# A change to a kernel

A Trainium2 kernel in raw Bass. Each change is traced through the code before it is run; then its result is given, and at the end why.

## The inputs

From the reference program:

~~~python
D_MODEL = 1024
BATCH = 1
SEQ = 256
DEPTH = 2
HEAD_DIM = 64
EPS = 1e-6
A_HEADS = 4
A_PATTERNS = ((128, 1), (512, 4), (2048, 16))
A_BLOCK = 128
ROPE_THETA = 500000.0
ROPE_DIM = HEAD_DIM // 4
R_HEADS = 4
R_QK_DIM = 64
R_V_DIM = 128
R_CHUNK = 128
R_ROPE_THETA = 10000.0
S_CHANNELS = 256
S_GROUP = 16
S_GROUPS = S_CHANNELS // S_GROUP
S_STATE = 64
A_WIDTH = A_HEADS * HEAD_DIM
R_WIDTH = R_HEADS * R_V_DIM
MIX_WIDTH = A_WIDTH + R_WIDTH + S_CHANNELS
IN_SPLITS = (A_WIDTH, A_WIDTH, A_WIDTH, R_HEADS * R_QK_DIM, R_HEADS * R_QK_DIM, R_WIDTH, R_WIDTH, S_CHANNELS)
IN_COLS = sum(IN_SPLITS)
D_FF = 2816
N_EXPERTS = 8
TOP_K = 2
D_FF_EXPERT = 3584
kernel_name = "hybrid_dilated_retention_s5_moe_block"
_drawn_inputs = setup_inputs
def setup_inputs(seed: int = 0) -> dict:
    key = jax.random.key(seed)
    ks = iter(jax.random.split(key, 32))
    f32 = jnp.float32
    L = DEPTH
    NE = (DEPTH + 1) // 2
    NO = DEPTH // 2
    G, P = S_GROUPS, S_STATE
    def nrm(shape, scale):
        return jax.random.normal(next(ks), shape, f32) * scale
    return {
        "x": nrm((BATCH, SEQ, D_MODEL), 1.0),
        "norm1_g": 1.0 + nrm((L, D_MODEL), 0.02),
        "w_in": nrm((L, D_MODEL, IN_COLS), D_MODEL ** -0.5),
        "q_norm_g": 1.0 + nrm((L, HEAD_DIM), 0.02),
        "k_norm_g": 1.0 + nrm((L, HEAD_DIM), 0.02),
        "ret_gn_g": 1.0 + nrm((L, R_WIDTH), 0.02),
        "ssm_a_re": -0.5 + nrm((L, G, P), 0.01),
        "ssm_a_im": jnp.pi * jnp.arange(P, dtype=f32)[None, None, :] + nrm((L, G, P), 0.01),
        "ssm_b_re": nrm((L, G, P, S_GROUP), (2 * S_GROUP) ** -0.5),
        "ssm_b_im": nrm((L, G, P, S_GROUP), (2 * S_GROUP) ** -0.5),
        "ssm_c_re": nrm((L, G, S_GROUP, P), 0.5),
        "ssm_c_im": nrm((L, G, S_GROUP, P), 0.5),
        "ssm_d": nrm((L, S_CHANNELS), 0.5),
        "ssm_log_dt": jax.random.uniform(next(ks), (L, G), f32, math.log(1e-3), math.log(1e-1)),
        "ssm_glu_w": nrm((L, S_CHANNELS, S_CHANNELS), S_CHANNELS ** -0.5),
        "ssm_glu_b": nrm((L, S_CHANNELS), 0.01),
        "w_out": nrm((L, MIX_WIDTH, D_MODEL), MIX_WIDTH ** -0.5),
        "norm2_g": 1.0 + nrm((L, D_MODEL), 0.02),
        "ffn_w_gate": nrm((NE, D_MODEL, D_FF), D_MODEL ** -0.5),
        "ffn_w_up": nrm((NE, D_MODEL, D_FF), D_MODEL ** -0.5),
        "ffn_w_down": nrm((NE, D_FF, D_MODEL), D_FF ** -0.5),
        "moe_router": nrm((NO, D_MODEL, N_EXPERTS), D_MODEL ** -0.5),
        "moe_w_gate": nrm((NO, N_EXPERTS, D_MODEL, D_FF_EXPERT), D_MODEL ** -0.5),
        "moe_w_up": nrm((NO, N_EXPERTS, D_MODEL, D_FF_EXPERT), D_MODEL ** -0.5),
        "moe_w_down": nrm((NO, N_EXPERTS, D_FF_EXPERT, D_MODEL), D_FF_EXPERT ** -0.5),
    }
def setup_inputs(seed=0):
    import zlib
    import numpy as np
    out = dict(_drawn_inputs(seed))
    spreads = {}
    factors = {'q_norm_g': 8.0, 'k_norm_g': 8.0, 'ssm_a_re': 39.228, 'ssm_glu_b': 22.123}
    for name, (base, spread) in spreads.items():
        noise = np.random.default_rng([zlib.crc32(name.encode()), seed]).standard_normal(out[name].shape)
        drawn = base * np.exp(spread * noise) if base else spread * noise
        out[name] = jnp.asarray(drawn.astype(out[name].dtype))
    for name, factor in factors.items():
        out[name] = (out[name] * factor).astype(out[name].dtype)
    return out
~~~

## The kernel

This version passes the check below. Parts that the changes do not touch are left out, as marked.

~~~python
from contextlib import ExitStack
import numpy as np
# ... lines 3 to 8 stand in the diff
AX_X = mybir.AxisListType.X
P = 128
SEQ, D = 256, 1024
NT = SEQ // P
KC = D // P
HD = 64
HEADS = 4
RV = 128
GROUPS, GC, STATES = 16, 16, 64
CH = 8
NCH = SEQ // CH
EPS = 1e-6
BLK = 512
PROJ = 2304
NE = 8
# ... lines 24 to 31 left out
NCONST = _at
# ... lines 33 to 39 left out
NPAR = _at
def constants():
# ... lines 42 to 53 left out
    for nm, theta, rot in (("A", 500000.0, 16), ("R", 10000.0, 64)):
        half = rot // 2
# ... lines 56 to 68 left out
    put("decay", np.stack([np.concatenate([dT[h, 0:P, :], dT[h, P:, P:]], 1) for h in range(HEADS)], 1))
    put("sg", np.stack([np.where(p < 64, -1, 1), np.where(p < 64, 1, -1)], 1))
    put("rev", np.tile(np.arange(NE, 0, -1), (P, 1)))
# ... lines 72 to 79 left out
    return mixer(0), mixer(1)
def trunk(nc, a, out):
    x, w_in, w_out = a["x"], a["w_in"], a["w_out"]
    w_gate, w_up, w_down = a["ffn_w_gate"], a["ffn_w_up"], a["ffn_w_down"]
    m_gate, m_up, m_down = a["moe_w_gate"], a["moe_w_up"], a["moe_w_down"]
    FU = w_gate.shape[2] // 256
    MU = m_gate.shape[3] // BLK
# ... lines 87 to 94 stand in the diff
    BASE = [0, MIX + FFN_TILES]
    gu_at = lambda u: MIX + 2 if u == 0 else MIX + 3 * u + 1
    d_at = lambda u: MIX + 3 * u + (5 if u < FU - 1 else 3)
    mgu_at = lambda u: 4 if u == 0 else 6 * u + 2
    md_at = lambda u: 6 * u + (10 if u < MU - 1 else 6)
    with ExitStack() as ctx:
        def sem(name):
            return ctx.enter_context(nc.semaphore(name))
# ... lines 103 to 187 stand in the diff
            v = cst[:, o:o + n]
            if len(shape) > 1:
                names = "abcd"[:len(shape)]
                v = v.rearrange(f"p ({' '.join(names)}) -> p {' '.join(names)}",
                                **{k: s for k, s in zip(names, shape)})
            return v
        def R(l, name, *shape):
            o, n = PO[name]
            v = par[:, l, o:o + n]
            if len(shape) > 1:
                names = "abcd"[:len(shape)]
                v = v.rearrange(f"p ({' '.join(names)}) -> p {' '.join(names)}",
                                **{k: s for k, s in zip(names, shape)})
            return v
        ident = C("ident")
        x_in, cst_in, par_in, router_in = sem("x_in"), sem("cst_in"), sem("par_in"), sem("router_in")
        tile_in = [sem(f"tile_in{s}") for s in range(RA)]
        tile_used = sem("tile_used")
        mtile_in = [sem(f"mtile_in{s}") for s in range(RM)]
        mtile_used = sem("mtile_used")
        ss_ready, rstd_ready, xs_ready = sem("ss_ready"), sem("rstd_ready"), sem("xs_ready")
        nT_ps, xnT_ready = sem("nT_ps"), sem("xnT_ready")
        proj_ready, u_ready = sem("proj_ready"), sem("u_ready")
        u_out, u_in = sem("u_out"), sem("u_in")
        sincos_arg, trig_ready, poles_ready, prep_ready = (
            sem("sincos_arg"), sem("trig_ready"), sem("poles_ready"), sem("prep_ready"))
        prepT_ps, prepT_ev, K_raw, K_ready, toep_in = (
            sem("prepT_ps"), sem("prepT_ev"), sem("K_raw"), sem("K_ready"), sem("toep_in"))
        x_ps, x_sb, scan_ready, hs_ready, y_ps = (
            sem("x_ps"), sem("x_sb"), sem("scan_ready"), sem("hs_ready"), sem("y_ps"))
        perm_ps, gelu_ready, y_out, z_in = sem("perm_ps"), sem("gelu_ready"), sem("y_out"), sem("z_in")
        glu_ps, sgm_ready, mixS_ready = sem("glu_ps"), sem("sgm_ready"), sem("mixS_ready")
        sq_ready, ssq_ready, rq_ready = sem("sq_ready"), sem("ssq_ready"), sem("rq_ready")
        qk_ready, qr_ready, qkT_ps, qkT_ready = sem("qk_ready"), sem("qr_ready"), sem("qkT_ps"), sem("qkT_ready")
        s_ps, s_masked, negm_ready, exp_ready, p_ready = (
            sem("s_ps"), sem("s_masked"), sem("negm_ready"), sem("exp_ready"), sem("p_ready"))
        pT_ps, PT_ready, att_ps = sem("pT_ps"), sem("PT_ready"), sem("att_ps")
        rs_ps, AT_ready, ry_ps = sem("rs_ps"), sem("AT_ready"), sem("ry_ps")
        var_ready, rvar_ready, mixed_ready = sem("var_ready"), sem("rvar_ready"), sem("mixed_ready")
        mT_ps, mixT_ready, h1_ready = sem("mT_ps"), sem("mixT_ready"), sem("h1_ready")
        sil_ready, hT_ready, h2_ready = sem("sil_ready"), sem("hT_ready"), sem("h2_ready")
        lg_ps, lgm_ready, lge_ready, mask_ready, pos_ps, hot_ready, flag_ready = (
# ... lines 230 to 238 stand in the diff
        block = ctx.enter_context(nc.Block())
        class Steps:
            def __init__(self, eng, s):
                self.eng, self.s, self.n = eng, s, 0
            def add(self, ins):
                ins.then_inc(self.s, 1)
                self.n += 1
# ... lines 246 to 251 left out
        def _(sp):
            sp.dma_start(h[:, :, :], x[0].rearrange("(t p) d -> p t d", p=P)).then_inc(x_in, 16)
            sp.dma_start(cst, a["consts"]).then_inc(cst_in, 16)
            sp.dma_start(par[:, :, :], a["params"]).then_inc(par_in, 16)
            sp.dma_start(router, a["router"]).then_inc(router_in, 16)
            def tile(k, dst_shape, src):
                if k >= RA:
                    sp.wait_ge(tile_used, k - RA + 1)
                v = ringA[k % RA].rearrange("p (c n) -> p c n", c=dst_shape)
                sp.dma_start(v, src).then_inc(tile_in[k % RA], 16)
# ... lines 262 to 272 left out
            k0 = MIX
            tile(k0, KC, rows(w_gate[0], 0, KC, 0, 256))
            tile(k0 + 1, KC, rows(w_up[0], 0, KC, 0, 256))
            with sp.Fori(0, PAIRS) as i:
                for j in range(2):
                    for m, w in ((0, w_gate), (1, w_up), (2, w_down)):
                        kk = k0 + 2 + 3 * j + m
                        sp.wait_ge(tile_used, i * 6 + (kk - RA + 1))
# ... lines 281 to 285 left out
                        sp.dma_start(v, src).then_inc(tile_in[kk % RA], 16)
            tile(k0 + FFN_TILES - 1, 2, w_down[0].rearrange("(u c p) n -> u p c n", c=2, p=P)[FU - 1])
            mixer_tiles(1)
            def mtile(m, e):
                if m < 4:
                    kind, u, half = "gu"[m // 2], 0, m % 2
                elif m >= ET - 2:
                    kind, u, half = "d", MU - 1, m % 2
                else:
                    r = (m - 4) % 6
                    u = (m - 4) // 6 + 1
                    kind, half = "gud"[r // 2], r % 2
                    if kind == "d":
                        u -= 1
                if kind == "d":
                    r0 = (4 * u + 2 * half) * P
# ... lines 302 to 304 left out
                return 4, w[0][e, half * 4 * P:(half + 1) * 4 * P, u * BLK:(u + 1) * BLK].rearrange(
                    "(c p) n -> p c n", p=P)
            def mload(m, e):
                c, src = mtile(m, e)
                sp.dma_start(ringM[m % RM].rearrange("p (c n) -> p c n", c=c), src).then_inc(mtile_in[m % RM], 16)
            def expert_pass(ps):
                used0 = ps * NE * ET
                for m in range(RM):
                    if ps == 0 and m < RA:
                        last = max(k for k in range(BASE[1] + MIX) if k % RA == m)
                        sp.wait_ge(tile_used, last + 1)
# ... lines 316 to 330 stand in the diff
            more = sp.value_load(flag[0:1, 0:1], min_val=0, max_val=1)
            with sp.If(more > 0):
                expert_pass(1)
            sp.wait_ge(out_ready, 1)
            sp.dma_start(out[0].rearrange("(t p) d -> p t d", p=P), h[:, :, :]).then_inc(out_done, 16)
            sp.wait_ge(out_done, 16)
        def s5_setup(l, eng, lk):
            def tt(o, x0, x1, op):
                lk.add(eng.tensor_tensor(o, x0, x1, op))
            def ts(o, x0, s1, s2=None, o0=ALU.mult, o1=None):
                lk.add(eng.tensor_scalar(o, x0, s1, s2, o0, o1) if o1 is not None
                       else eng.tensor_scalar(o, x0, s1, None, o0))
            sg, sg2 = C("sg")[:, 0:1], C("sg")[:, 1:2]
            S = lambda n: pv[:, n, :]
            mag, sn, cs, rden = S(0), S(1), S(2), S(3)
            nr, f1, f2, f3, f4, fre, fim, fs, fns = (S(n) for n in range(9, 18))
            are, aim = R(l, "are"), R(l, "aim")
# ... lines 348 to 425 left out
        def _(pool):
# ... lines 427 to 512 left out
        def _(act):
# ... lines 514 to 535 left out
            def blk(l, b):
                idx = {4: 0, 0: 1, 1: 2, 2: 3, 3: 4}[b]
                act.wait_ge(tile_used, BASE[l] + 2 * (idx + 1))
                for t in range(NT):
                    bank = {4: 4, 0: 0, 1: 2, 2: 4, 3: 0}[b] + t
                    if b == 4:
                        s.activation(proj[:, t, 2048:2304], PB[bank][:, 0:256], ACT.Silu).then_inc(proj_ready, 1)
                    elif b == 3:
                        s.activation(proj[:, t, 1536:1792], PB[bank][:, 0:256], ACT.Copy).then_inc(proj_ready, 1)
                        s.activation(proj[:, t, 1792:2048], PB[bank][:, 256:512], ACT.Silu).then_inc(proj_ready, 1)
                    else:
                        s.activation(proj[:, t, b * BLK:(b + 1) * BLK], PB[bank], ACT.Copy).then_inc(proj_ready, 1)
            norm(0)
            trig(0)
            for l in range(2):
# ... lines 551 to 557 left out
                s.activation(xs[:, :, 0:512], proj[:, :, 0:512], ACT.Square).then_inc(sq_ready, 1)
                blk(l, 1)
                for q in range(4):
                    act.wait_ge(prepT_ps, 8 * l + q + 1)
                    s.activation(Wl[:, 4 * q:4 * q + 4, :].rearrange("p a b -> p (a b)"), PB[6 + q % 2],
                                 ACT.Copy).then_inc(prepT_ev, 1)
                for q in range(4):
                    act.wait_ge(prepT_ps, 8 * l + 4 + q + 1)
                    s.activation(Kall[0:GC, 4 * q:4 * q + 4, :, :].rearrange("p g a b -> p (g a b)"),
                                 PB[6 + q % 2][0:GC, :], ACT.Copy).then_inc(K_raw, 1)
                blk(l, 2)
                for q in range(2):
                    act.wait_ge(qkT_ps, 4 * l + q + 1)
                    s.activation(qkT[:, 2 * q:2 * q + 2, :].rearrange("p a b -> p (a b)"), PB[2 + q],
                                 ACT.Copy).then_inc(qkT_ready, 1)
                blk(l, 3)
                for t in range(NT):
                    for hh in range(HEADS):
# ... lines 576 to 578 left out
                        s.activation(E[:, hh, c0:c1], E[:, hh, c0:c1], ACT.Exp,
                                     bias=st[:, 88 + 4 * t + hh:89 + 4 * t + hh]).then_inc(exp_ready, 1)
                for q in range(2):
                    act.wait_ge(qkT_ps, 4 * l + 2 + q + 1)
                    s.activation(qkT[:, 4 + 2 * q:6 + 2 * q, :].rearrange("p a b -> p (a b)"), PB[4 + q],
                                 ACT.Copy).then_inc(qkT_ready, 1)
                act.wait_ge(y_ps, l + 1)
                s.activation(G.rearrange("p a b -> p (a b)"), PB[7], ACT.Gelu_apprx_tanh).then_inc(gelu_ready, 1)
                for hh in range(HEADS):
                    act.wait_ge(pT_ps, 4 * l + hh + 1)
                    s.activation(PT[:, hh, :], PB[2 + hh % 2][:, 0:384], ACT.Copy).then_inc(PT_ready, 1)
                for j in range(2):
                    act.wait_ge(glu_ps, l + 1)
                    s.activation(sgm[:, j, :, :].rearrange("p a b -> p (a b)"), PB[6][:, 256 * j:256 * j + 256],
                                 ACT.Sigmoid, bias=R(l, "glub")[:, j:j + 1]).then_inc(sgm_ready, 1)
                for c in range(6):
                    act.wait_ge(mT_ps, 3 * l + c // 2 + 1)
                    src = PB[c // 2][:, 256 * (c % 2):256 * (c % 2) + 256]
                    if c < 2:
                        s.activation(xnT[:, c, :], src, ACT.Copy).then_inc(mixT_ready, 1)
                    else:
                        s.activation(xnT[:, c, :], src, ACT.Copy,
                                     scale=R(l, "gn")[:, c - 2:c - 1]).then_inc(mixT_ready, 1)
                act.wait_ge(h1_ready, 4 * (l + 1))
                norm(2 * l + 1)
                if l == 0:
                    trig(1)
                    def silu(used, p):
                        act.wait_ge(tile_used, used)
                        s.activation(fsil[p], PB[p], ACT.Silu).then_inc(sil_ready, 1)
                    silu(gu_at(0), 0)
                    silu(gu_at(1), 1)
                    with act.Fori(0, PAIRS - 1) as i:
                        for j in range(2):
                            act.wait_ge(hT_ready, i * 2 + (j + 1))
                            silu(i * 6 + gu_at(j + 2), j)
                    act.wait_ge(hT_ready, FU - 2)
                    silu(gu_at(FU - 1), 0)
# ... lines 617 to 652 stand in the diff
            with act.If(more > 0):
                expert_pass(1)
        @block.vector
        def _(dve):
            lk = Steps(dve, dve_step)
            v = nc.vector
            dve.wait_ge(par_in, 16)
# ... lines 660 to 663 left out
            for l in range(2):
                PR = 12 * l
                for f in range(2):
# ... lines 667 to 669 left out
                    v.tensor_copy(uTr[:, f, :, :].rearrange("p s k -> p k s"),
                                  PB[6 + f][:, 0:256].rearrange("p (k s) -> p k s", s=CH)).then_inc(u_ready, 1)
# ... lines 672 to 685 left out
                def rope(col, half, cos, sin, tmp, done, val):
                    n = 8 * half
                    for t in range(NT):
# ... lines 689 to 700 left out
                        v.tensor_tensor(x1, q[0], q[1], ALU.subtract).then_inc(done, 1)
                        v.tensor_tensor(x2, q[2], q[3], ALU.add).then_inc(done, 1)
                        dve.wait_ge(done, val + 2 * t + 2)
# ... lines 704 to 707 left out
                v.tensor_copy(flat(xsb), PB[6]).then_inc(x_sb, 1)
# ... lines 709 to 714 left out
                if l:
                    dve.wait_ge(y_out, 16 * CH * l)
                v.tensor_tensor_scan(flat(G), flat(mg), flat(t1), 0.0, ALU.mult, ALU.add).then_inc(scan_ready, 1)
# ... lines 718 to 725 left out
                v.tensor_tensor(Hs[:, :, 1:NCH + 1], t1, t2, ALU.subtract).then_inc(hs_ready, 1)
                for hh in range(HEADS):
                    dve.wait_ge(s_ps, 4 * l + hh + 1)
                    if hh == 0:
                        dve.wait_ge(toep_in, 16 * CH * (l + 1))
# ... lines 731 to 796 left out
                if l == 0:
                    def product(val, p):
                        dve.wait_ge(sil_ready, val)
                        v.tensor_tensor(fhT[p].rearrange("p a b -> p (a b)"), fsil[p], PB[2 + p],
                                        ALU.mult).then_inc(hT_ready, 1)
# ... lines 802 to 823 left out
            v.tensor_tensor(lg, PB[4][:, 0:16].rearrange("p (t e) -> p t e", t=NT), e8(S2(0)),
                            ALU.subtract).then_inc(lgm_ready, 1)
# ... lines 826 to 857 left out
            v.tensor_scalar(flag[:, 0:1], S2(11)[:, 0:1], float(P), None, ALU.is_gt).then_inc(flag_ready, 1)
            v.memset(PH[:, :, NE, :], 0.0).then_inc(first_y, 1)
            def expert_pass(ps):
                if ps:
                    lk.link(v.tensor_scalar(slot, slot, -float(P), None, ALU.add))
                for e in range(NE):
                    for t in range(NT):
                        v.tensor_scalar(PH[:, t, e, :], C("iota"), slot[:, t, e:e + 1], None,
                                        ALU.is_equal).then_inc(hot_ready, 1)
                        v.tensor_scalar(PG[:, t, e, :], C("iota"), slot[:, t, e:e + 1], gate[:, t, e:e + 1],
                                        ALU.is_equal, ALU.mult).then_inc(hot_ready, 1)
# ... lines 869 to 908 stand in the diff
            with dve.If(more > 0):
                expert_pass(1)
            v.memset(rt[:, 0:16], 0.0).then_inc(out_ready, 1)
        @block.tensor
        def _(pe):
            m = nc.tensor.matmul
            tr = nc.tensor.transpose
            pe.wait_ge(cst_in, 16)
            def norm_turn(n):
                for q in range(4):
                    for c in range(2):
                        for t in range(NT):
                            if q == 0 and c == 0:
                                pe.wait_ge(xs_ready, NT * n + t + 1)
                            kc = 2 * q + c
                            last = tr(PB[q][:, 256 * c + 128 * t:256 * c + 128 * t + 128],
                                      xs[:, t, kc * P:(kc + 1) * P], ident)
                    last.then_inc(nT_ps, 1)
            def arrived(k):
                pe.wait_ge(tile_in[k % RA], 16 * (k // RA + 1))
            def block_of(l, b, idx):
                b0 = {4: 4, 0: 0, 1: 2, 2: 4, 3: 0}[b]
                for kh in range(2):
# ... lines 932 to 934 left out
                    for c in range(4):
                        kc = 4 * kh + c
                        if idx == 0:
                            pe.wait_ge(xnT_ready, KC * 2 * l + kc + 1)
# ... lines 939 to 950 left out
            for l in range(2):
# ... lines 952 to 975 left out
                pe.wait_ge(u_in, 16 * CH * (l + 1))
# ... lines 977 to 1088 left out
                if l == 0:
# ... lines 1090 to 1092 left out
                    def gate_up(kk, i, p, first):
                        for which in range(2):
                            w = turns_in(kk + which, i).rearrange("p (c n) -> p c n", c=KC)
                            for j in range(2):
                                for kc in range(KC):
                                    if first and which == 0 and j == 0:
                                        pe.wait_ge(xnT_ready, KC + max(kc + 1, 2))
                                    last = m(PB[2 * which + p][:, 256 * j:256 * j + 256],
                                             w[:, kc, P * j:P * (j + 1)], xnT[:, kc, :],
                                             start=kc == 0, stop=kc == KC - 1)
                            last.then_inc(tile_used, 1)
                    def down(kk, i, p, first, final):
                        w = turns_in(kk, i).rearrange("p (c n) -> p c n", c=2)
                        for j in range(2):
                            for t in range(NT):
                                for n in range(2):
                                    last = m(PB[4 + 2 * n + t], fhT[p][:, j, t * P:(t + 1) * P],
                                             w[:, j, n * BLK:(n + 1) * BLK], start=first and j == 0,
                                             stop=final and j == 1, skip_group_check=True)
                        last.then_inc(tile_used, 1)
# ... lines 1113 to 1129 left out
            for t in range(NT):
                for kc in range(KC):
                    if t == 0:
                        pe.wait_ge(xnT_ready, 3 * KC + kc + 1)
# ... lines 1134 to 1143 left out
            def expert_pass(ps):
                G0 = (NE + 1) * ps
                def gather(e):
                    for half in range(2):
                        for c in range(4):
                            kc = 4 * half + c
                            for t in range(NT):
                                hot = (PH[:, t, e, :] if isinstance(e, int)
                                       else PH[:, t, bass.ds(e, 1), :].rearrange("p a b -> p (a b)"))
                                last = m(PB[1 + 2 * half][:, 128 * c:128 * c + 128], xs[:, t, kc * P:(kc + 1) * P],
                                         hot, start=t == 0, stop=t == NT - 1)
                        last.then_inc(xg_ps, 1)
                def scatter(q):
                    t, n = q // 2, q % 2
                    m(PB[7], PTcur[:, t * P:(t + 1) * P], yb[:, n * BLK:(n + 1) * BLK],
                      start=True, stop=True).then_inc(sc_ps, 1)
                pe.wait_ge(first_y, 1)
                pe.wait_ge(hot_ready, 32 * ps + 4)
                gather(0)
                pe.wait_ge(hot_ready, 32 * ps + 32)
                for e in range(NE):
                    for t in range(NT):
                        c0 = 256 * (e % 2) + 128 * t
                        last = tr(PB[4 + e // 2][:, c0:c0 + 128], PG[:, t, e, :], ident)
                    if e % 2:
                        last.then_inc(gT_ps, 1)
                pe.wait_ge(PTg_ready, 4 * (ps + 1))
# ... lines 1171 to 1192 stand in the diff
                            last = tr(PB[6][:, 128 * k:128 * k + 128], mh[:, u % 2, 128 * k:128 * k + 128], ident)
# ... lines 1194 to 1221 stand in the diff
                    down(MU - 1)
                pe.wait_ge(yA_ready, NE + G0 + 1)
                pe.wait_ge(yD_ready, 2 * (NE + G0 + 1))
                for q in range(4):
                    if q:
# ... lines 1227 to 1234 stand in the diff
            with pe.If(more > 0):
                expert_pass(1)
_WEIGHTS = ["x", "w_in", "w_out", "ffn_w_gate", "ffn_w_up", "ffn_w_down", "moe_w_gate", "moe_w_up", "moe_w_down"]
def small_params(i):
    def cols(v):
        return v.reshape(-1, P).T
    def both(a, b):
# ... lines 1242 to 1245 left out
    for l in range(2):
        br, bi = (i[n][l].transpose(1, 0, 2).reshape(STATES, -1) for n in ("ssm_b_re", "ssm_b_im"))
        cr, ci = (i[n][l].transpose(2, 0, 1).reshape(STATES, -1) for n in ("ssm_c_re", "ssm_c_im"))
        skip = np.zeros((P, GROUPS, GC), np.float32)
        for c in range(GC):
            skip[c, :, c] = i["ssm_d"][l].reshape(GROUPS, GC)[:, c]
# ... lines 1252 to 1258 left out
    return np.ascontiguousarray(np.stack(layers, 1), dtype=np.float32)
# ... lines 1260 to 1274 left out
~~~

## The check

Each version is built for the chip and then run in the instruction-level simulator with its race detector on. The run must end, and the outputs must be finite and agree with the reference within bounds. A version can fail by a data race, a semaphore race, a deadlock, NaN or inf, wrong values, a read of memory that it has not written, or a refusal by the build. The simulator fills memory that was never written with NaN and refuses most reads of bytes that still belong to an earlier tile.

## Change 1, to the kernel above

~~~diff
--- before.py
+++ after.py
@@ -3,6 +3,7 @@
 import concourse.bass as bass
 from concourse import mybir
 F32 = mybir.dt.float32
+F32R = mybir.dt.float32r
 I32 = mybir.dt.int32
 ALU = mybir.AluOpType
 ACT = mybir.ActivationFunctionType
@@ -87,8 +88,9 @@
     assert FU % 2 == 1 and MU % 2 == 1 and FU >= 3 and MU >= 5
     PAIRS = (FU - 1) // 2
     ET = 6 * MU
-    RA, RM = 6, 14
-    assert ET % RM == 0
+    RA, RM = 6, 7
+    RS = 3
+    assert ET % RM == 0 and ET % RS == 0
     ER = ET // RM
     MIX = 14
     FFN_TILES = 3 * FU
@@ -103,85 +105,84 @@
         psum = ctx.enter_context(nc.psum_tensor("psum", [P, 8, BLK], F32))
         PB = [psum[:, b, :] for b in range(8)]
         top = [0]
-        ARENA = 52800
-        arena = ctx.enter_context(nc.sbuf_tensor("arena", [P, ARENA], F32))
-        flag = ctx.enter_context(nc.sbuf_tensor("flag", [P, 2], I32))
+        ARENA = 53152
+        base = -(-nc.sbuf_base // 64) * 64
+        flag = nc.alloc_sbuf_tensor_at("flag", [P, 2], I32, offset=base + 4 * ARENA)
         scr_u = nc.dram_tensor("scratch_u", [256, 256], F32, kind="Internal").ap()
         scr_y = nc.dram_tensor("scratch_y", [256, 256], F32, kind="Internal").ap()
-        def take(*shape, at=None):
+        def take(name, *shape, at=None, dtype=F32):
             n = int(np.prod(shape))
-            o = top[0] if at is None else at
             if at is None:
-                top[0] += n
-            assert o + n <= ARENA, (o + n, ARENA)
-            v = arena[:, o:o + n]
-            names = "abcd"[:len(shape)]
-            if len(shape) > 1:
-                v = v.rearrange(f"p ({' '.join(names)}) -> p {' '.join(names)}",
-                                **{k: s for k, s in zip(names, shape)})
-            return v
-        h = take(NT, D)
-        cst = take(NCONST)
-        par = take(2, NPAR)
-        router = take(KC, NE)
-        xs = take(NT, D)
-        xnT = take(KC, SEQ)
-        st = take(256)
+                at = top[0]
+                top[0] += -(-n // 8) * 8
+            assert at + n <= ARENA, (name, at + n, ARENA)
+            t = nc.alloc_sbuf_tensor_at(name, [P, *shape], dtype, offset=base + 4 * at)
+            return t[tuple(slice(None) for _ in range(len(shape) + 1))]
+        def take_r(name, *shape):
+            return take(name, *shape, dtype=F32R)
+        h = take("h", NT, D)
+        cst = take("cst", NCONST)
+        par = take("par", 2, NPAR)
+        router = take("router", KC, NE)
+        xs = take("xs", NT, D)
+        xnT = take("xnT", KC, SEQ)
+        st = take("st", 256)
         ringA_at = top[0]
-        ringA = [take(2048) for _ in range(RA)]
+        ringA = [take(f"ringA{k}", 2048) for k in range(RA)]
         mix_at = top[0]
-        proj = take(NT, PROJ)
+        proj = take("proj", NT, PROJ)
         qk_at = top[0]
-        qkT = take(8, SEQ)
-        take(256)
-        vt = take(GROUPS, CH + 1, GC, at=qk_at)
-        wt = take(GROUPS, CH, GC, at=qk_at)
+        qkT = take("qkT", 8, SEQ)
+        top[0] += 256
+        vt = take("vt", GROUPS, CH + 1, GC, at=qk_at)
+        wt = take("wt", GROUPS, CH, GC, at=qk_at)
         E_at = top[0]
-        E = take(HEADS, 384)
-        PT = take(HEADS, 384)
-        AT = take(HEADS, 384)
-        Wpre = take(GROUPS, CH, GC, at=E_at)
-        Kall = take(GROUPS, CH, GC, at=E_at + 2048)
-        uTr = take(2, CH, NCH)
-        U = take(GROUPS, NCH)
-        xsb = take(GROUPS, NCH)
-        t1 = take(GROUPS, NCH)
-        t2 = take(GROUPS, NCH)
-        G = take(GROUPS, NCH)
-        Hs = take(GROUPS, NCH + 1)
-        zT = take(2, CH, NCH)
-        sgm = take(2, CH, NCH)
-        cosT = take(GROUPS, NCH)
-        sinT = take(GROUPS, NCH)
-        mg = take(GROUPS, NCH)
-        Mt = take(GROUPS, CH, GC)
-        Wl = take(GROUPS, P)
-        V = take(GROUPS, CH + 1, GC)
-        Tre = take(32, CH + 1)
-        Tim = take(32, CH + 1)
-        ptmp = take(4, 256)
-        pv = take(24, GROUPS)
-        prs = take(GROUPS, CH + 1)
-        tims = take(GROUPS, CH)
-        Bb1 = take(GROUPS, GC)
-        Bb2 = take(GROUPS, GC)
+        E = take("E", HEADS, 384)
+        PT = take("PT", HEADS, 384)
+        AT = take("AT", HEADS, 384)
+        Wpre = take("Wpre", GROUPS, CH, GC, at=E_at)
+        Kall = take("Kall", GROUPS, CH, GC, at=E_at + 2048)
+        uTr = take("uTr", 2, CH, NCH)
+        U = take("U", GROUPS, NCH)
+        xsb = take("xsb", GROUPS, NCH)
+        t1 = take("t1", GROUPS, NCH)
+        t2 = take("t2", GROUPS, NCH)
+        G = take("G", GROUPS, NCH)
+        Hs = take("Hs", GROUPS, NCH + 1)
+        zT = take("zT", 2, CH, NCH)
+        sgm = take("sgm", 2, CH, NCH)
+        cosT = take("cosT", GROUPS, NCH)
+        sinT = take("sinT", GROUPS, NCH)
+        mg = take("mg", GROUPS, NCH)
+        Mt = take("Mt", GROUPS, CH, GC)
+        Wl = take("Wl", GROUPS, P)
+        V = take("V", GROUPS, CH + 1, GC)
+        Tre = take("Tre", 32, CH + 1)
+        Tim = take("Tim", 32, CH + 1)
+        ptmp = take("ptmp", 4, 256)
+        pv = take("pv", 24, GROUPS)
+        prs = take("prs", GROUPS, CH + 1)
+        tims = take("tims", GROUPS, CH)
+        Bb1 = take("Bb1", GROUPS, GC)
+        Bb2 = take("Bb2", GROUPS, GC)
         rtA = xs[:, 1, 512:1024].rearrange("p (a b) -> p a b", a=4)
-        fsil = [take(BLK, at=mix_at + 512 * i) for i in range(2)]
-        fhT = [take(2, SEQ, at=mix_at + 1024 + 512 * i) for i in range(2)]
+        fsil = [take(f"fsil{i}", BLK, at=mix_at + 512 * i) for i in range(2)]
+        fhT = [take(f"fhT{i}", 2, SEQ, at=mix_at + 1024 + 512 * i) for i in range(2)]
         moe_at = mix_at + (RM - RA) * 2048
-        ringM = ringA + [take(2048, at=mix_at + 2048 * i) for i in range(RM - RA)]
-        top[0] = moe_at
-        xgT = take(KC, P)
-        PH = take(NT, NE + 1, P)
+        ringM = ringA + [take(f"ringM{i}", 2048, at=mix_at + 2048 * i) for i in range(RM - RA)]
+        top[0] = -(-moe_at // 16) * 16
+        whi, wlo = take_r("whi", RS, 2048), take_r("wlo", RS, 2048)
+        xgh, xgl = take_r("xgh", KC, P), take_r("xgl", KC, P)
+        mhh, mhl = take_r("mhh", 2, 4, P), take_r("mhl", 2, 4, P)
+        PH = take("PH", NT, NE + 1, P)
         PG_at = top[0]
-        PG = take(NT, NE, P)
-        PTg = take(NE, SEQ)
-        PTcur = take(SEQ)
-        msil = [take(BLK, at=PG_at + BLK * i) for i in range(2)]
-        mh = take(2, BLK, at=PG_at + 2 * BLK)
-        mhT = take(2, 4, P)
-        yb = take(D)
-        rt = take(320)
+        PG = take("PG", NT, NE, P)
+        PTg = take("PTg", NE, SEQ)
+        PTcur = take("PTcur", SEQ)
+        msil = [take(f"msil{i}", BLK, at=PG_at + BLK * i) for i in range(2)]
+        mh = take("mh", 2, BLK, at=PG_at + 2 * BLK)
+        yb = take("yb", D)
+        rt = take("rt", 320)
         assert top[0] <= ARENA, top[0]
         def C(name, *shape):
             o, n = CO[name]
@@ -230,9 +231,10 @@
             sem("lg_ps"), sem("lgm_ready"), sem("lge_ready"), sem("mask_ready"), sem("pos_ps"),
             sem("hot_ready"), sem("flag_ready"))
         gT_ps, PTg_ready, first_y = sem("gT_ps"), sem("PTg_ready"), sem("first_y")
-        xg_ps, xgA_ready, xgD_ready = sem("xg_ps"), sem("xgA_ready"), sem("xgD_ready")
-        msil_ready, mh_ready, mhT_ps, mhT_ready = (
-            sem("msil_ready"), sem("mh_ready"), sem("mhT_ps"), sem("mhT_ready"))
+        xg_ps, xgh_ready, xgl_ready = sem("xg_ps"), sem("xgh_ready"), sem("xgl_ready")
+        whi_ready, wlo_ready = sem("whi_ready"), sem("wlo_ready")
+        msil_ready, mh_ready, mhT_ps, mhh_ready, mhl_ready = (
+            sem("msil_ready"), sem("mh_ready"), sem("mhT_ps"), sem("mhh_ready"), sem("mhl_ready"))
         yA_ready, yD_ready, sc_ps, sc_done, out_ready, out_done = (
             sem("yA_ready"), sem("yD_ready"), sem("sc_ps"), sem("sc_done"), sem("out_ready"), sem("out_done"))
         dve_step, act_step, pool_step, pool_z = sem("dve_step"), sem("act_step"), sem("pool_step"), sem("pool_z")
@@ -316,15 +318,16 @@
                     elif ps == 0:
                         sp.wait_ge(h1_ready, 4 * 2)
                     else:
-                        sp.wait_ge(mtile_used, used0 - RM + m + 1)
+                        sp.wait_ge(wlo_ready, used0 - RM + m + 1)
                     mload(m, 0)
                 with sp.Fori(0, NE - 1) as e:
                     for m in range(ET):
-                        sp.wait_ge(mtile_used, e * ET + (used0 + m + 1))
                         n = m + RM
+                        if n != 8:
+                            sp.wait_ge(wlo_ready, e * ET + (used0 + m + 1 + (n == 7)))
                         mload(n % ET, e + n // ET)
                 for m in range(ET - RM):
-                    sp.wait_ge(mtile_used, (NE - 1) * ET + used0 + m + 1)
+                    sp.wait_ge(wlo_ready, (NE - 1) * ET + used0 + m + 1)
                     mload(m + RM, NE - 1)
             expert_pass(0)
             sp.wait_ge(flag_ready, 1)
@@ -617,36 +620,54 @@
             act.wait_ge(lgm_ready, 1)
             s.activation(rt[:, 0:16], rt[:, 0:16], ACT.Exp).then_inc(lge_ready, 1)
             def expert_pass(ps):
+                n0, k0, G0 = ps * NE * MU, ps * NE * ET, ps * (NE + 1)
+                def high(e, mt):
+                    if isinstance(e, int) and k0 + e * ET + mt < RS:
+                        pass
+                    else:
+                        act.wait_ge(mtile_used, e * ET + (k0 + mt - RS + 1))
+                    act.wait_ge(mtile_in[mt % RM], e * (16 * ER) + 16 * (ps * NE * ER + mt // RM + 1))
+                    s.activation(whi[:, mt % RS, :], ringM[mt % RM], ACT.Copy).then_inc(whi_ready, 1)
+                def gathered(e):
+                    for kc in range(KC):
+                        if kc % 4 == 0:
+                            act.wait_ge(xg_ps, e * 2 + (2 * G0 + kc // 4 + 1))
+                        s.activation(xgh[:, kc, :], PB[1 + 2 * (kc // 4)][:, 128 * (kc % 4):128 * (kc % 4) + 128],
+                                     ACT.Copy, scale=R(1, "g2")[:, kc:kc + 1]).then_inc(xgh_ready, 1)
+                def silu(e, u):
+                    act.wait_ge(mtile_used, e * ET + (k0 + mgu_at(u)))
+                    if u >= 2:
+                        act.wait_ge(mh_ready, e * MU + (n0 + u - 1))
+                    s.activation(msil[u % 2], PB[u % 2], ACT.Silu).then_inc(msil_ready, 1)
+                def turned(e, u):
+                    act.wait_ge(mhT_ps, e * MU + (n0 + u + 1))
+                    s.activation(mhh[:, u % 2, :, :].rearrange("p a b -> p (a b)"), PB[6],
+                                 ACT.Copy).then_inc(mhh_ready, 1)
+                def expert(e, final):
+                    for c in range(ET):
+                        if c + RS - 1 < ET or not final:
+                            high(e, c + RS - 1)
+                        for u in range(MU):
+                            if mgu_at(u) == c + 1:
+                                silu(e, u)
+                            if u and mgu_at(u) - 2 == c + 1:
+                                turned(e, u - 1)
+                        if c + 1 == mgu_at(MU - 1):
+                            gathered(e + 1)
+                            turned(e, MU - 1)
+                    act.wait_ge(mh_ready, e * MU + (n0 + MU))
+                    act.wait_ge(mtile_used, e * ET + (k0 + ET))
+                    s.activation(yb[:, 0:BLK], PB[4], ACT.Copy).then_inc(yA_ready, 1)
+                for mt in range(RS - 1):
+                    high(0, mt)
                 for q in range(4):
                     act.wait_ge(gT_ps, 4 * ps + q + 1)
                     s.activation(PTg[:, 2 * q:2 * q + 2, :].rearrange("p a b -> p (a b)"), PB[4 + q],
                                  ACT.Copy).then_inc(PTg_ready, 1)
-                def gathered(val):
-                    act.wait_ge(xg_ps, val)
-                    for kc in range(4):
-                        s.activation(xgT[:, kc, :], PB[1][:, 128 * kc:128 * kc + 128], ACT.Copy,
-                                     scale=R(1, "g2")[:, kc:kc + 1]).then_inc(xgA_ready, 1)
-                gathered(2 * (NE + 1) * ps + 1)
-                with act.Fori(0, NE) as e:
-                    n0, k0 = ps * NE * MU, ps * NE * ET
-                    def silu(u):
-                        act.wait_ge(mtile_used, e * ET + (k0 + mgu_at(u)))
-                        s.activation(msil[u % 2], PB[u % 2], ACT.Silu).then_inc(msil_ready, 1)
-                    def turned(u):
-                        act.wait_ge(mhT_ps, e * MU + (n0 + u + 1))
-                        s.activation(mhT[:, u % 2, :, :].rearrange("p a b -> p (a b)"), PB[6],
-                                     ACT.Copy).then_inc(mhT_ready, 1)
-                    silu(0)
-                    for u in range(1, MU):
-                        if u >= 2:
-                            act.wait_ge(mh_ready, e * MU + (n0 + u - 1))
-                        silu(u)
-                        turned(u - 1)
-                    gathered(e * 2 + (2 * (NE + 1) * ps + 3))
-                    turned(MU - 1)
-                    act.wait_ge(mh_ready, e * MU + (n0 + MU))
-                    act.wait_ge(mtile_used, e * ET + (k0 + ET))
-                    s.activation(yb[:, 0:BLK], PB[4], ACT.Copy).then_inc(yA_ready, 1)
+                gathered(0)
+                with act.Fori(0, NE - 1) as e:
+                    expert(e, False)
+                expert(NE - 1, True)
             act.wait_ge(flag_ready, 1)
             more = act.value_load(flag[0:1, 0:1], min_val=0, max_val=1)
             expert_pass(0)
@@ -869,40 +890,66 @@
                 v.memset(yb[:, 0:BLK], 0.0).then_inc(yA_ready, 1)
                 v.memset(yb[:, BLK:D], 0.0).then_inc(yD_ready, 1)
                 v.memset(PTcur, 0.0).then_inc(yD_ready, 1)
-                def gathered(val):
-                    dve.wait_ge(xg_ps, val)
-                    for kc in range(4, KC):
-                        v.tensor_scalar(xgT[:, kc, :], PB[3][:, 128 * (kc - 4):128 * (kc - 3)],
-                                        R(1, "g2")[:, kc:kc + 1], None, ALU.mult).then_inc(xgD_ready, 1)
+                n0, k0, G0 = ps * NE * MU, ps * NE * ET, ps * (NE + 1)
+                s0 = 4 * G0
+                def low(e, mt):
+                    dve.wait_ge(whi_ready, e * ET + (k0 + mt + 1))
+                    v.tensor_tensor(wlo[:, mt % RS, :], ringM[mt % RM], whi[:, mt % RS, :].bitcast(F32),
+                                    ALU.subtract).then_inc(wlo_ready, 1)
+                def gathered(e):
+                    for kc in range(KC):
+                        if kc % 4 == 0:
+                            dve.wait_ge(xgh_ready, e * KC + (KC * G0 + kc + 4))
+                        v.scalar_tensor_tensor(xgl[:, kc, :], PB[1 + 2 * (kc // 4)][:, 128 * (kc % 4):128 * (kc % 4) + 128],
+                                               R(1, "g2")[:, kc:kc + 1], xgh[:, kc, :].bitcast(F32),
+                                               ALU.mult, ALU.subtract).then_inc(xgl_ready, 1)
+                def product(e, u):
+                    dve.wait_ge(msil_ready, e * MU + (n0 + u + 1))
+                    if u >= 2:
+                        dve.wait_ge(mhT_ps, e * MU + (n0 + u - 1))
+                    v.tensor_tensor(mh[:, u % 2, :], msil[u % 2], PB[2 + u % 2], ALU.mult).then_inc(mh_ready, 1)
+                def turned(e, u):
+                    dve.wait_ge(mhh_ready, e * MU + (n0 + u + 1))
+                    v.tensor_tensor(mhl[:, u % 2, :, :].rearrange("p a b -> p (a b)"), PB[6],
+                                    mhh[:, u % 2, :, :].rearrange("p a b -> p (a b)").bitcast(F32),
+                                    ALU.subtract).then_inc(mhl_ready, 1)
                 def scattered(q, val):
                     t, n = q // 2, q % 2
                     dve.wait_ge(sc_ps, val)
                     hn = h[:, t, n * BLK:(n + 1) * BLK]
                     v.tensor_tensor(hn, hn, PB[7], ALU.add).then_inc(sc_done, 1)
+                def expert(e, final):
+                    for c in range(ET):
+                        if c + RS - 1 < ET or not final:
+                            low(e, c + RS - 1)
+                        for u in range(MU):
+                            if mgu_at(u) == c + 1:
+                                product(e, u)
+                            if u and mgu_at(u) - 2 == c + 1:
+                                if u <= 4:
+                                    if u > 1:
+                                        dve.wait_ge(sc_done, e * 4 + (s0 + u - 1))
+                                    scattered(u - 1, e * 4 + (s0 + u))
+                                turned(e, u - 1)
+                        if c + 1 == mgu_at(MU - 1):
+                            gathered(e + 1)
+                            turned(e, MU - 1)
+                    dve.wait_ge(mtile_used, e * ET + (k0 + ET))
+                    v.tensor_copy(yb[:, BLK:D], PB[5]).then_inc(yD_ready, 1)
+                    hot = PTg[:, e, :] if isinstance(e, int) else PTg[:, bass.ds(e, 1), :].rearrange("p a b -> p (a b)")
+                    v.tensor_copy(PTcur, hot).then_inc(yD_ready, 1)
                 dve.wait_ge(h1_ready, 8)
-                gathered(2 * (NE + 1) * ps + 2)
-                with dve.Fori(0, NE) as e:
-                    n0 = ps * NE * MU
-                    s0 = ps * 4 * (NE + 1)
-                    for u in range(MU):
-                        dve.wait_ge(msil_ready, e * MU + (n0 + u + 1))
-                        if u >= 2:
-                            dve.wait_ge(mhT_ps, e * MU + (n0 + u - 1))
-                        v.tensor_tensor(mh[:, u % 2, :], msil[u % 2], PB[2 + u % 2],
-                                        ALU.mult).then_inc(mh_ready, 1)
-                        if u < 4:
-                            if u:
-                                dve.wait_ge(sc_done, e * 4 + (s0 + u))
-                            scattered(u, e * 4 + (s0 + u + 1))
-                    gathered(e * 2 + (2 * (NE + 1) * ps + 4))
-                    dve.wait_ge(mtile_used, e * ET + (ps * NE * ET + ET))
-                    v.tensor_copy(yb[:, BLK:D], PB[5]).then_inc(yD_ready, 1)
-                    dve.wait_ge(PTg_ready, 4 * (ps + 1))
-                    v.tensor_copy(PTcur, PTg[:, bass.ds(e, 1), :].rearrange("p a b -> p (a b)")).then_inc(yD_ready, 1)
+                for mt in range(RS - 1):
+                    low(0, mt)
+                gathered(0)
+                dve.wait_ge(PTg_ready, 4 * (ps + 1))
+                with dve.Fori(0, NE - 1) as e:
+                    expert(e, False)
+                expert(NE - 1, True)
                 for q in range(4):
-                    dve.wait_ge(sc_done, ps * 4 * (NE + 1) + 4 * NE + q)
-                    scattered(q, ps * 4 * (NE + 1) + 4 * NE + q + 1)
-                dve.wait_ge(sc_done, (ps + 1) * 4 * (NE + 1))
+                    dve.wait_ge(sc_done, s0 + 4 * NE + q)
+                    scattered(q, s0 + 4 * NE + q + 1)
+                dve.wait_ge(sc_done, s0 + 4 * (NE + 1))
             dve.wait_ge(flag_ready, 1)
             more = dve.value_load(flag[0:1, 0:1], min_val=0, max_val=1)
             expert_pass(0)
@@ -1171,22 +1218,23 @@
                 with pe.Fori(0, NE) as e:
                     n0, s0 = ps * NE * MU, ps * 4 * (NE + 1)
                     def came(mt):
-                        pe.wait_ge(mtile_in[mt % RM], e * (16 * ER) + 16 * (ps * NE * ER + mt // RM + 1))
-                        return ringM[mt % RM]
-                    def gate_up(u):
-                        mt = 0 if u == 0 else 6 * u - 2
-                        if u >= 2:
-                            pe.wait_ge(mh_ready, e * MU + (n0 + u - 1))
-                        for which in range(2):
-                            for half in range(2):
-                                w = came(mt + 2 * which + half).rearrange("p (c n) -> p c n", c=4)
-                                for c in range(4):
-                                    kc = 4 * half + c
-                                    if u == 0 and which == 0:
-                                        pe.wait_ge(xgD_ready if half else xgA_ready, e * 4 + (4 * G0 + c + 1))
-                                    last = m(PB[2 * which + u % 2], xgT[:, kc, :], w[:, c, :],
-                                             start=kc == 0, stop=kc == KC - 1)
-                                last.then_inc(mtile_used, 1)
+                        pe.wait_ge(wlo_ready, e * ET + (ps * NE * ET + mt + 1))
+                        return whi[:, mt % RS, :], wlo[:, mt % RS, :]
+                    def three(o, ah, al, bh, bl, start, stop):
+                        m(o, ah, bh, start=start, stop=False, skip_group_check=True)
+                        m(o, ah, bl, start=False, stop=False, skip_group_check=True)
+                        return m(o, al, bh, start=False, stop=stop, skip_group_check=True)
+                    def gate_or_up(u, which):
+                        mt = (0 if u == 0 else 6 * u - 2) + 2 * which
+                        for half in range(2):
+                            wh, wl = (w.rearrange("p (c n) -> p c n", c=4) for w in came(mt + half))
+                            for c in range(4):
+                                kc = 4 * half + c
+                                if u == 0 and which == 0:
+                                    pe.wait_ge(xgl_ready, e * KC + (KC * G0 + kc + 1))
+                                last = three(PB[2 * which + u % 2], xgh[:, kc, :], xgl[:, kc, :],
+                                             wh[:, c, :], wl[:, c, :], kc == 0, kc == KC - 1)
+                            last.then_inc(mtile_used, 1)
                     def turn(u):
                         pe.wait_ge(mh_ready, e * MU + (n0 + u + 1))
                         for k in range(4):
@@ -1194,28 +1242,34 @@
                         last.then_inc(mhT_ps, 1)
                     def down(u):
                         mt = 6 * u + 8 if u < MU - 1 else 6 * u + 4
-                        pe.wait_ge(mhT_ready, e * MU + (n0 + u + 1))
+                        pe.wait_ge(mhl_ready, e * MU + (n0 + u + 1))
                         for half in range(2):
-                            w = came(mt + half).rearrange("p (c n) -> p c n", c=2)
+                            wh, wl = (w.rearrange("p (c n) -> p c n", c=2) for w in came(mt + half))
                             for c in range(2):
                                 j = 2 * half + c
                                 for n in range(2):
-                                    last = m(PB[4 + n], mhT[:, u % 2, j, :], w[:, c, n * BLK:(n + 1) * BLK],
-                                             start=u == 0 and j == 0, stop=u == MU - 1 and j == 3,
-                                             skip_group_check=True)
+                                    cols = slice(n * BLK, (n + 1) * BLK)
+                                    last = three(PB[4 + n], mhh[:, u % 2, j, :], mhl[:, u % 2, j, :],
+                                                 wh[:, c, cols], wl[:, c, cols],
+                                                 u == 0 and j == 0, u == MU - 1 and j == 3)
                             last.then_inc(mtile_used, 1)
-                    for u in range(MU):
-                        gate_up(u)
-                        if u == 0:
+                    gate_or_up(0, 0)
+                    gate_or_up(0, 1)
+                    for u in range(1, MU):
+                        if u >= 2:
+                            pe.wait_ge(mh_ready, e * MU + (n0 + u - 1))
+                        else:
+                            pe.wait_ge(xgl_ready, e * KC + (KC * G0 + KC))
                             pe.wait_ge(yA_ready, e + (G0 + 1))
                             pe.wait_ge(yD_ready, e * 2 + (2 * G0 + 2))
-                        if u < 4:
-                            if u:
-                                pe.wait_ge(sc_done, e * 4 + (s0 + u))
-                            scatter(u)
-                        if u:
-                            turn(u - 1)
-                            down(u - 1)
+                        gate_or_up(u, 0)
+                        if u <= 4:
+                            if u > 1:
+                                pe.wait_ge(sc_done, e * 4 + (s0 + u - 1))
+                            scatter(u - 1)
+                        turn(u - 1)
+                        gate_or_up(u, 1)
+                        down(u - 1)
                     pe.wait_ge(sc_done, e * 4 + (s0 + 4))
                     gather(e + 1)
                     turn(MU - 1)
@@ -1227,8 +1281,7 @@
                         pe.wait_ge(sc_done, 4 * (NE + G0) + q)
                     scatter(q)
                 pe.wait_ge(sc_done, 4 * (NE + G0 + 1))
-                pe.wait_ge(xgA_ready, 4 * (NE + G0 + 1))
-                pe.wait_ge(xgD_ready, 4 * (NE + G0 + 1))
+                pe.wait_ge(xgl_ready, KC * (NE + G0 + 1))
             pe.wait_ge(flag_ready, 1)
             more = pe.value_load(flag[0:1, 0:1], min_val=0, max_val=1)
             expert_pass(0)
~~~

### Trace

1. Hunks in diff order.
 - `F32R` is defined.
 - `RA, RM = 6, 7`, `RS = 3`; both must divide `ET`.
 - Arena views become named tensors at fixed offsets. `ARENA` goes 52800 to 53152, `flag` sits after it, and `take` pads to 8 words.
 - `whi`, `wlo`, `xgh`, `xgl`, `mhh`, `mhl` (F32R) replace `xgT`, `mhT` and ring slots 7 to 13.
 - Semaphores `xgh_ready`, `xgl_ready`, `whi_ready`, `wlo_ready`, `mhh_ready`, `mhl_ready` replace `xgA_ready`, `xgD_ready`, `mhT_ready`.
 - SP: ring reuse waits on `wlo_ready`.
 - Scalar engine: `high`, `gathered`, `silu`, `turned`, last expert peeled.
 - Vector engine: `low`, residuals, `product`, `scattered`.
 - PE: three matmuls per product in banks 0 to 5; gate and up split around `turn` (bank 6) and `scatter` (bank 7); final wait on `xgl_ready`.

2. Space. MU = 3584/512 = 7, ET = 42, 42 % 7 = 0, 42 % 3 = 0, ER = 6. From `mix_at` in words: ring tile 2048, `whi`+`wlo` 12288, four splits 4096, `PH` 2304, `PG` 2048, `PTg` 2048, `PTcur` 256, `yb` 1024, `rt` 320, total 26432. The old layout was 16384+1024+2304+2048+2048+256+1024+1024+320 = 26432. The mixer view is larger, 26848, and its internal sizes are all multiples of 8. Padding therefore arises only at `cst` and `par` (at most 7 words each) and at the 16-word rounding of `moe_at`; 352 words were added. In bytes: 4 × 53152 = 212608, plus `flag` 8 = 212616. The Trainium skill's SBUF page gives about 208 KiB usable, 212992 bytes, so 376 bytes remain for `base`. The value of `nc.sbuf_base` is not printed; nothing printed shows an overflow.

3. Do the new tensors overwrite live mixer data? `whi` begins at `mix_at+2048`, over `proj`. ACT passes `act.wait_ge(h1_ready, 4 * (l + 1))` = 8 before its last norm, ahead of `high(0, 0)`. `wlo` is written by DVE, which produces `h1_ready`, after `whi_ready`. Ring slot 6 is loaded after `sp.wait_ge(h1_ready, 4 * 2)`. `msil` and `mh` alias `PG`: ACT waits `gT_ps` before any `msil`, and DVE waits `PTg_ready` before any `product`. The overlays are ordered. DRAM names are in left-out lines, so nothing is concluded about a name such as `"router"`.

4. Operand legality. ACT writes F32R with `Copy`; in `gathered` DVE writes F32R from one PSUM tensor plus one SBUF tensor and a pointer scalar. The PSUM page permits at most one PSUM tensor input, and that holds in `scalar_tensor_tensor` and in `turned`. Both matmul operands are F32R, with 128 stationary and 512 moving columns into one F32 bank. The residual reads use `.bitcast(F32)`, the same width.

5. Ring reuse at SP. Tiles 0 to 6 load first. Loading n = 7 waits `wlo_ready` ≥ e·42+2. Does n = 8, with no wait, overwrite tile 1 early? The preceding wait already needs low 0 and low 1; closed. A middle trip, n = 21 (m = 14), waits 15: tile 14 is split, and slot 21 % 7 = 0 is tile 14's slot. n = 42 (m = 35) waits 36 and loads tile 0 of e+1 into slot 0. The last loop, m = 34, waits 7·42+35 and loads tile 41. `low` follows `whi_ready`, so ACT's ring read is complete too. For ps = 1, m = 0 waits 336−7+1 = 330, right. One DMA per slot is in flight, so `mtile_in` is unambiguous: ACT's tile 42 waits e·96+16·7, which is the next expert's first load.

6. The split ring of three. `high(mt)` waits `mtile_used` ≥ mt−2, so PE has finished tile mt−3, the slot's owner. `low` follows `whi_ready`, giving `wlo` the same protection and ordering its own rewrite. PE waits `wlo_ready` ≥ mt+1 and thereby also has `whi`. Symbolic e = 0, mt = 2 waits 0. No overwrite found.

7. Can three slots deadlock? PE consumes gate(0) and up(0) = 0..3, then gate(u) = 6u−2, 6u−1, turn(u−1), up(u) = 6u, 6u+1, down(u−1) = 6u+2, 6u+3.
 - Prologue: ACT makes highs 0, 1, then `PTg`, then `gathered(0)`; DVE makes lows 0, 1, then xgl. PE can gather meanwhile.
 - c = 3: high 5 needs used 3; `silu(0)` needs used 4, and lows 0..3 need only highs already issued.
 - c = 5: high 7 needs used 5. Then `turned(0)` needs gate(1) (tiles 4, 5), scatter(0), and turn(0), whose `mh_ready` came at c = 3. DVE has issued low 7 before waiting for scatter(0).
 - c = 37: high 39, `silu(6)` needs used 38; gather then follows down(5) = 38, 39, both split. `turned(6)` uses the product issued before the gather wait.
 - c = 40, 41: highs 42, 43 need used 40, 41. PE gets tile 41 from low 41 at c = 39. The peeled expert omits both.
 Every waited event lies behind work already issued; no cycle.

8. Gather buffers. ACT uses banks 1 and 3; DVE waits `xgh_ready` 4 for bank 1 and 8 for bank 3. Do they share a bank? ACT has left bank 1 before DVE starts it. The PSUM page makes concurrent reads collide, and this handoff prevents them. PE writes banks 1 and 3 at u = 1 only after `pe.wait_ge(xgl_ready, e * KC + (KC * G0 + KC))`. gather(e+1) follows turn(5), which waited for the product reading bank 3, itself after the silu of bank 1. `xgh` is rewritten only after `xg_ps`, behind all gate and up matmuls; the TensorE page has matmuls complete in program order.

9. Gate, up and turn banks. gate(u) waits product u−2, freeing banks u%2 and 2+u%2. The next expert's banks 0, 2 were freed by turn(6)'s `mh_ready`. Bank 6 is rewritten by turn(u) after down(u−1) waited `mhl_ready`, so both ACT and DVE are done. `mhh`/`mhl` slot u%2 is rewritten after `mhT_ps` u+1, later in PE order than down(u−2). With seven units, u = 6 and the next u = 0 share slot 0; turn(0) follows down(6). `mh` waits turn(u−2), and `msil` waits product u−2 or the end-of-expert `mh_ready`.

10. Scatter and output. Does moving scatter one unit break counts? PE at u = 1 waits `yA_ready` e+G0+1 and `yD_ready` 2e+2G0+2, before down(0) touches banks 4 and 5. u = 2..4 wait `sc_done` 4e+s0+1..3; DVE meets them in `scattered(u-1, ...)`, and PE waits 4 before gather. Rewriting `yb` and `PTcur` waits used 42, behind all four scatters. Repeated updates of one `h` block are covered by DVE's own `sc_done` waits.

11. Values. `three` computes ah·bh + ah·bl + al·bh, with `start` only on the first member of each bank's group. Only lo·lo is dropped. The last expert's gather uses e = 8, the zeroed slice of `PH`; `xgl_ready` reaches 8·9 = 72 per pass, matching the final PE wait.

12. Weighing. The riskiest new access is `whi`/`wlo` slot reuse with three slots; `act.wait_ge(mtile_used, e * ET + (k0 + mt - RS + 1))` together with `whi_ready` closes it. What stays open is the narrow byte margin and the unseen allocator rules on names and offsets. No printed line shows a failure, so the forecast is that the kernel passes.

Verdict before the run: it passes the check (chance of passing: 80 in 100).

### Result

The version passed the check.

## Why change 1 passed

A near version failed with a data race:

~~~text
PsumBankConflict: PSUM bank conflict (core 0): DVE READ(psum) and the earlier Activation READ(psum) both use PSUM bank 1, partitions 0-31, and nothing orders them: the earlier instruction is Activation instruction #166 and engine DVE is only synchronized with Activation instructions through #163.
Prior Instruction I-1599 : ACT Activation out=[dt.float32r@xgh_102_set+384:[[1024, 128], [1, 128]]] in=[dt.float32@psum_set+896:[[4096, 128], [1, 128]], 0, dt.float32@par_52_set+2001:[[3980, 128], [1, 1]], 0] func=ActivationFunctionType.Copy  update:S[xgh_ready]++1
[cut]
~~~

From that version to this one:

~~~diff
--- before.py
+++ after.py
@@ -323,6 +323,7 @@
                 with sp.Fori(0, NE - 1) as e:
                     for m in range(ET):
-                        sp.wait_ge(wlo_ready, e * ET + (used0 + m + 1))
                         n = m + RM
+                        if n != 8:
+                            sp.wait_ge(wlo_ready, e * ET + (used0 + m + 1 + (n == 7)))
                         mload(n % ET, e + n // ET)
                 for m in range(ET - RM):
@@ -898,5 +899,6 @@
                 def gathered(e):
                     for kc in range(KC):
-                        dve.wait_ge(xgh_ready, e * KC + (KC * G0 + kc + 1))
+                        if kc % 4 == 0:
+                            dve.wait_ge(xgh_ready, e * KC + (KC * G0 + kc + 4))
                         v.scalar_tensor_tensor(xgl[:, kc, :], PB[1 + 2 * (kc // 4)][:, 128 * (kc % 4):128 * (kc % 4) + 128],
                                                R(1, "g2")[:, kc:kc + 1], xgh[:, kc, :].bitcast(F32),
~~~

The place most easily broken is the PSUM drain of a gathered expert. ACT copies bank 1, then bank 3, into `xgh` in four slices per bank, and DVE reads the same banks again for `xgl`. The passing line is `if kc % 4 == 0: dve.wait_ge(xgh_ready, e * KC + (KC * G0 + kc + 4))`. DVE therefore enters bank 1 after count 4 and bank 3 after count 8, when ACT has left each.

The near version waited `kc + 1` per slice. At kc = 0 that needs only ACT's first copy. The message names the later one: out `xgh` +384 and in `psum` +896, which is 512 + 384, so bank 1, slice 3, Activation #166. DVE was synchronized only through #163, slice 0. The addresses differ, yet the bank is shared.

The rule comes from the PSUM skill page and the message alike: two engines may not be in one bank × quadrant at once, reads against reads included.

The other reuse risks are closed as well. Three-slot `whi`/`wlo` reuse waits `mtile_used` ≥ mt−2 and then `whi_ready`. Bank 6 passes from ACT to DVE by `mhh_ready` and back to PE by `mhl_ready`.

The trace in hindsight. The forecast was right. Step 8 decided it: it asked whether ACT and DVE share a bank and closed that with counts 4 and 8, the very line the near version lacked. Step 3 rested partly on left-out lines for the producer of `h1_ready` and for DRAM names. Step 2 left `nc.sbuf_base` open with 376 bytes to spare; the build's acceptance settles that doubt and the name and offset doubt for this build. The result says nothing about a chip run, which is not run.

To carry over. When a second engine starts to read a PSUM tile that another engine drains in slices, check that its first wait covers the other engine's last access to that whole bank, not just the matching slice.
